# A change to a kernel

A Trainium2 kernel in raw Bass. Each change is traced through the code before it is run; then its result is given, and at the end why.

## The inputs

From the reference program:

~~~python
D_MODEL = 1024
BATCH = 1
SEQ = 256
DEPTH = 1
SC_WIDTH = D_MODEL
CONV_K = 3
GMLP_WIDTH = D_MODEL
GMLP_GROUPS = 8
GMLP_GROUP_DIM = GMLP_WIDTH // GMLP_GROUPS
CHUNK = 128
N_EXPERTS = 32
TOP_K = 4
D_FF = D_MODEL
SWIGLU_LIMIT = 7.0
SWIGLU_ALPHA = 1.702
MOE_BLOCK = 256
NORM_EPS = 1e-6
D_IN = 3 * SC_WIDTH + 2 * GMLP_WIDTH + 2 * D_MODEL
kernel_name = "hybrid_conv_gmlp_moe_adaln_trunk"
_drawn_inputs = setup_inputs
def setup_inputs(seed: int = 0) -> dict:
    key = jax.random.key(seed)
    ks = jax.random.split(key, 19)
    def nrm(k, shape, std):
        return jax.random.normal(k, shape, jnp.float32) * std
    return {
        "x": nrm(ks[0], (BATCH, SEQ, D_MODEL), 1.0),
        "c": nrm(ks[1], (BATCH, D_MODEL), 1.0),
        "w_ada": nrm(ks[2], (DEPTH, D_MODEL, 6 * D_MODEL), 0.5 * D_MODEL ** -0.5),
        "b_ada": nrm(ks[3], (DEPTH, 6 * D_MODEL), 0.1),
        "norm_mix_g": 1.0 + nrm(ks[4], (DEPTH, D_MODEL), 0.05),
        "w_in": nrm(ks[5], (DEPTH, D_MODEL, D_IN), D_MODEL ** -0.5),
        "conv_w": nrm(ks[6], (DEPTH, CONV_K, SC_WIDTH), CONV_K ** -0.5),
        "w_spatial": nrm(ks[7], (DEPTH, GMLP_GROUPS, CHUNK, CHUNK), CHUNK ** -0.5),
        "b_spatial": 1.0 + nrm(ks[8], (DEPTH, GMLP_GROUPS, CHUNK), 0.1),
        "ln_v_g": 1.0 + nrm(ks[9], (DEPTH, GMLP_WIDTH), 0.05),
        "w_out": nrm(ks[10], (DEPTH, D_MODEL, D_MODEL), D_MODEL ** -0.5),
        "norm_ffn_g": 1.0 + nrm(ks[11], (DEPTH, D_MODEL), 0.05),
        "router_w": nrm(ks[12], (DEPTH, D_MODEL, N_EXPERTS), D_MODEL ** -0.5),
        "router_b": nrm(ks[13], (DEPTH, N_EXPERTS), 0.01),
        "w_gate_up": nrm(ks[14], (DEPTH, N_EXPERTS, D_MODEL, 2 * D_FF), D_MODEL ** -0.5),
        "b_gate_up": nrm(ks[15], (DEPTH, N_EXPERTS, 2 * D_FF), 0.02),
        "w_down": nrm(ks[16], (DEPTH, N_EXPERTS, D_FF, D_MODEL), D_FF ** -0.5),
        "b_down": nrm(ks[17], (DEPTH, N_EXPERTS, D_MODEL), 0.02),
        "final_norm_g": 1.0 + nrm(ks[18], (D_MODEL,), 0.05),
    }
def setup_inputs(seed=0):
    import zlib
    import numpy as np
    out = dict(_drawn_inputs(seed))
    spreads = {}
    factors = {'b_spatial': 3.601, 'ln_v_g': 6.097, 'router_b': 11.754, 'b_gate_up': 8.0, 'b_down': 8.0}
    for name, (base, spread) in spreads.items():
        noise = np.random.default_rng([zlib.crc32(name.encode()), seed]).standard_normal(out[name].shape)
        drawn = base * np.exp(spread * noise) if base else spread * noise
        out[name] = __import__('jax').numpy.asarray(drawn.astype(out[name].dtype))
    for name, factor in factors.items():
        out[name] = (out[name] * factor).astype(out[name].dtype)
    return out
~~~

## The kernel

This version passes the check below. Parts that the changes do not touch are left out, as marked.

~~~python
import concourse.bass as bass
from concourse import mybir
from contextlib import ExitStack
def hybrid_trunk(nc, x_in, c_in, w_ada, b_ada, norm_mix_g, w_in, conv_w, w_spatial, b_spatial, ln_v_g,
                 w_out, norm_ffn_g, router_w, router_b, w_gate_up, b_gate_up, w_down, b_down,
                 final_norm_g, out):
    f32r = mybir.dt.float32r
    f32, i32, u32, bf16 = mybir.dt.float32, mybir.dt.int32, mybir.dt.uint32, mybir.dt.bfloat16
    ALU, ACT, AX = mybir.AluOpType, mybir.ActivationFunctionType, mybir.AxisListType
    ds = bass.ds
    P = 128
    DEPTH, D, D_IN = w_in.shape
    T = x_in.shape[1]
    E = router_w.shape[2]
    FF = w_down.shape[2]
    NG = w_spatial.shape[1]
    TOP_K = 4
    LIMIT, ALPHA, EPS = 7.0, 1.702, 1e-6
    TA = T // P
    KT = D // P
    HALF = 512
    NH = D // HALF
    CAP = 32
    MAXR = T // CAP
    NQ = P // CAP
    QC = D // NQ
# ... lines 27 to 29 left out
    QW = HALF // P
    assert DEPTH == 1 and T == 2 * P and D == 2 * HALF and FF == D and NG == KT and E == 32
    SC_X, SC_B, SC_C, U_, V_, GATE_A, GATE_B = range(7)
# ... lines 33 to 37 left out
    SPLITS = 2
# ... lines 39 to 45 left out
    split_units = [n for n, u in enumerate(units) if u[0] != "ada"]
# ... lines 47 to 50 left out
    with ctx:
        def sb(name, shape, dt=f32):
            return ctx.enter_context(nc.sbuf_tensor(name, shape, dt))
        def sem(name):
            return ctx.enter_context(nc.semaphore(name))
# ... lines 56 to 69 left out
        hT = sb("hT", [P, KT, T])
        mT = sb("mT", [P, KT, T])
        x_sb = sb("x_sb", [P, TA, D])
        HV = sb("HV", [P, TA, D])
        mod = sb("mod", [P, 3, HALF])
        EW = sb("EW", [P, 3 * HALF])
        b_gu = sb("b_gu", [P, HALF])
        ident = sb("ident", [P, P])
        iota = sb("iota", [P, CAP])
        pos = sb("pos", [P, TA, E])
        wts = sb("wts", [P, TA, E])
        cols = sb("cols", [P, 5 * KT])
        stat = sb("stat", [P, 64])
# ... lines 83 to 85 left out
        accA = tmp[:, 0:D].rearrange("p (t n) -> p t n", n=T)
        accB = tmp[:, D:2 * D].rearrange("p (t n) -> p t n", n=T)
        accC = tmp[:, 2 * D:3 * D].rearrange("p (t n) -> p t n", n=T)
        ws_nat = tmp[:, 0:D].rearrange("p (g s) -> p g s", g=NG)
        bs_all = tmp[:, 3 * D:4 * D].rearrange("p (g t) -> p g t", g=NG)
# ... lines 91 to 98 stand in the diff
        rb = late[:, 7 * P + E:7 * P + 2 * E]
        cT = late[:, 7 * P + 2 * E:7 * P + 2 * E + KT]
        shm = late[:, 7 * P + 2 * E + KT:7 * P + 2 * E + 2 * KT]
        scm = late[:, 7 * P + 2 * E + 2 * KT:7 * P + 2 * E + 3 * KT]
        sig = late[:, 8 * P:8 * P + HALF]
        stmp = late[:, 8 * P + HALF:8 * P + 2 * HALF]
        junk = [tmp[:, D:2 * D], tmp[:, 2 * D:3 * D]]
# ... lines 106 to 123 stand in the diff
            return slot(n, 2).rearrange("p (k n) -> p k n", k=KT)[:, rows_, :]
        PAIRS = SLOTS // 2
        GATE, UP, DOWN = range(3)
        TURN = PAIRS
# ... lines 128 to 136 left out
        SwT = work[:, 512:512 + T]
        hg = work[:, 768:768 + QC]
        hTg = work[:, 1024:1024 + QC].rearrange("p (q s) -> p q s", q=KQ)
        actT = work[:, 1280:1280 + QC].rearrange("p (q s) -> p q s", q=KQ)
        wts4 = work[:, 1280:1280 + TA * P].rearrange("p (a n) -> p a n", a=TA)
        sel = work[:, 1536:1536 + P].rearrange("p (j s) -> p j s", j=4)
        work2 = hT[:, :, :].rearrange("p k t -> p (k t)")
        yw = work2[:, 0:QC]
        yr = work2[:, QC:2 * QC]
        yp = work2[:, 2 * QC:2 * QC + PARTS * QC // 2].bitcast(bf16).rearrange("p (m n) -> p m n", m=PARTS)
        ST = work2[:, 4 * QC:4 * QC + T // 2].bitcast(bf16)
        gs, sg, ua = EW[:, 0:QC], EW[:, HALF:HALF + QC], EW[:, 2 * HALF:2 * HALF + QC]
        gfin = slot(block_slot(3 * (E - 2) + UP))[:, 0:D]
# ... lines 150 to 155 stand in the diff
        s_slot = [sem(f"s_slot{n}") for n in range(RING)]
        ada_used = sem("ada_used"); split_h = sem("split_h"); split_l = sem("split_l")
        c_ident = sem("c_ident"); c_iota = sem("c_iota"); c_late = sem("c_late"); pool_step = sem("pool_step")
        ws_masked = sem("ws_masked")
        dve_step = sem("dve_step")
        act_step = sem("act_step")
# ... lines 162 to 170 left out
        sec_act = sem("sec_act")
        sec_dve = sem("sec_dve")
        sp_done = sem("sp_done"); sp_used = sem("sp_used"); m_sum = sem("m_sum"); mh_ready = sem("mh_ready"); m_ready = sem("m_ready")
        hh_ready = sem("hh_ready"); hl_ready = sem("hl_ready")
# ... lines 175 to 181 stand in the diff
        wT_ready = sem("wT_ready"); table_ready = sem("table_ready"); y_zero = sem("y_zero"); pos_moved = sem("pos_moved"); over_ready = sem("over_ready")
        y_open = sem("y_open"); dn_zero = sem("dn_zero"); yw_ready = sem("yw_ready"); st_ready = sem("st_ready"); y_cut = sem("y_cut"); y_rest = sem("y_rest")
        s_block = [[sem(f"s_block{r}{q}") for q in range(4)] for r in range(PAIRS)]
        s_ready = sem("s_ready"); sw_ready = sem("sw_ready"); sel_ready = sem("sel_ready")
        gathered = sem("gathered"); hg_ready = sem("hg_ready"); hTg_done = sem("hTg_done")
# ... lines 187 to 196 left out
        out_v = w_out[0].rearrange("(k p) n -> p k n", p=P)
        gu_v = w_gate_up[0].rearrange("e (q k p) n -> e q p k n", k=2, p=P)
        dn_v = w_down[0].rearrange("e (q k p) n -> e q p k n", k=2, p=P)
        SS, VAR, STD, RST = 0, 4, 6, 8
# ... lines 201 to 206 stand in the diff
            return dve_order.index((h, s, b)) + 1
        act_order = [(h, s, b) for h in range(NH) for s in SECTIONS if s in (SC_C, GATE_A, U_, GATE_B) for b in range(2)]
        def act_bank(h, s, b):
            return act_order.index((h, s, b)) + 1
# ... lines 211 to 219 left out
        def part_of(t, c):
            k = KT // SPLITS
# ... lines 222 to 224 left out
        def _(sp):
            sp.dma_start(rows[4 * KT:5 * KT, :], c_in[0].rearrange("(k p) -> k p", p=P)).then_inc(s_rows, 16)
            sp.dma_start(rows[0:KT, :], norm_mix_g[0].rearrange("(k p) -> k p", p=P)).then_inc(s_rows, 16)
            sp.dma_start(rows[KT:4 * KT, :], conv_w[0].rearrange("j (k p) -> (j k) p", p=P)).then_inc(s_rows, 16)
            sp.dma_start(x_sb[:, :, :], x_in[0].rearrange("(a p) n -> p a n", p=P)).then_inc(s_x, 16)
            for n, (kind, s, h) in enumerate(units):
                if n >= RING:
                    m = n - RING
                    if m in ada_units:
                        sp.wait_ge(ada_used, ada_units.index(m) + 1)
                    else:
                        sp.wait_ge(split_l, SPLITS * (split_units.index(m) + 1))
# ... lines 237 to 243 left out
                if n == split_units[0]:
                    k = KT // SPLITS
                    sp.dma_start(dst[:, 0:k, :], src[:, 0:k, :]).then_inc(s_first, 16)
                    sp.dma_start(dst[:, k:KT, :], src[:, k:KT, :]).then_inc(s_slot[n % RING], 16)
                else:
                    sp.dma_start(dst, src).then_inc(s_slot[n % RING], 16)
                if n == split_units[1]:
                    sp.dma_start(ws_nat, w_spatial[0].rearrange("g t s -> t g s")).then_inc(s_ws, 16)
                    sp.dma_start(bs_all, b_spatial[0].partition_broadcast(P)).then_inc(s_bs, 16)
                    sp.dma_start(lng, ln_v_g[0].partition_broadcast(P)).then_inc(s_lng, 16)
                if n == split_units[3]:
                    for j in range(4):
                        sp.dma_start(mod[32 * j:32 * j + 32, 1:3, :], ba[j][1:3].partition_broadcast(32)).then_inc(s_bada_rest, 16)
                if n == split_units[5]:
                    gf = norm_ffn_g[0].rearrange("(j n) -> j n", j=NH)
                    for j in range(NH):
                        sp.dma_start(gffn[32 * j:32 * j + 32, :], gf[j].partition_broadcast(32)).then_inc(s_gffn, 16)
                    sp.dma_start(rw, router_w[0].rearrange("(k p) e -> p k e", p=P)).then_inc(s_rw, 16)
                    sp.dma_start(rb, router_b[0].partition_broadcast(P)).then_inc(s_rw, 16)
                    sp.dma_start(b_gu[:, :], b_gate_up[0].rearrange("e (j n) -> (e j) n", j=4)).then_inc(s_bgu, 16)
                    sp.wait_ge(cols_ready, 1)
                    sp.dma_start(b_dn[0:E, :], b_down[0]).then_inc(s_bdn, 16)
            def load(b, e, qs=range(4)):
                src = (gu_v[e, :, :, :, 0:FF], gu_v[e, :, :, :, FF:2 * FF], dn_v[e, :, :, :, :])[b % 3]
# ... lines 268 to 278 stand in the diff
            load(2, 0, (2, 3))
            load(3, 1, (0, 1))
            sp.wait_ge(mix_done, TA * NH)
            load(3, 1, (2, 3))
            load(4, 1)
            sp.wait_ge(table_ready, 1)
            load(1, 0, (3,))
            with sp.Fori(0, TURNS) as i:
                for b in range(PAIRS, PAIRS + 3 * TURN):
                    sp.wait_ge(released, 3 * TURN * i + b - PAIRS + 1)
                    load(b, TURN * i + b // 3)
            b = 3 * E - 1
            sp.wait_ge(released, b - PAIRS + 1)
            load(b, E - 1)
            sp.wait_ge(released, 3 * (E - 2) + UP + 1)
            sp.dma_start(gfin, final_norm_g[:].partition_broadcast(P)).then_inc(s_gfin, 16)
            for a in range(TA):
                sp.wait_ge(o_ready, NH * (a + 1))
                sp.dma_start(out[0, a * P:(a + 1) * P, :], x_sb[:, a, :]).then_inc(s_out, 16)
            sp.wait_ge(s_out, 16 * TA)
# ... lines 299 to 336 left out
        def _(act):
            A = nc.scalar.activation
            for j in range(4):
                act.dma_start(mod[32 * j:32 * j + 32, 0, :], ba[j][0].partition_broadcast(32)).then_inc(s_bada, 16)
            act.wait_ge(s_x, 16)
            for a in range(TA):
                A(junk[a], x_sb[:, a, :], ACT.Square, accum_out=stat[:, SS + a:SS + a + 1]).then_inc(x_sq, 1)
            act.wait_ge(x_var, 1)
            A(stat[:, STD:STD + TA], stat[:, VAR:VAR + TA], ACT.Sqrt).then_inc(x_std, 1)
            act.wait_ge(cols_ready, 1)
            A(cT, cols[:, 4 * KT:5 * KT], ACT.Silu).then_inc(silu_done, 1)
            def split_high(j, cs=range(SPLITS)):
                n = split_units[j]
                src = raw_slot(n).rearrange("p (k n) -> p k n", k=KT)
                for c in cs:
# ... lines 352 to 357 left out
                    A(part_of(wh[j % 2], c), part_of(src, c), ACT.Copy).then_inc(split_h, 1)
# ... lines 359 to 361 left out
            for k in range(KT // 2, KT):
                A(hf[:, k, :], B[k // 2][:, T * (k % 2):T * (k % 2) + T], ACT.Identity,
                  scale=scm[:, k:k + 1], bias=shm[:, k:k + 1]).then_inc(hT_act, 1)
            act.wait_ge(hT_dve, KT // 2)
            A(part_of(hh, 0), part_of(hf, 0), ACT.Copy).then_inc(hh_ready, 1)
            act.wait_ge(hT_act, KT // 2)
            A(part_of(hh, 1), part_of(hf, 1), ACT.Copy).then_inc(hh_ready, 1)
            split_high(0, (1,))
            split_high(1)
            for h in range(NH):
                split_high(2 + h)
                for a in range(TA):
                    act.wait_ge(v_done, NH * h + a + 1)
                    A(HV[:, a, h * HALF:(h + 1) * HALF], B[4 + 2 * h + a][:, :], ACT.Gelu,
                      accum_out=stat[:, VS + 2 * a + h:VS + 2 * a + h + 1]).then_inc(v_gelu, 1)
            act.wait_ge(v_mu, 1)
            for a in range(TA):
                A(junk[a], HV[:, a, :], ACT.Square, bias=stat[:, NMU + a:NMU + a + 1],
                  accum_out=stat[:, VSS + a:VSS + a + 1]).then_inc(v_sq, 1)
            act.wait_ge(v_var, 1)
            A(stat[:, VSTD:VSTD + TA], stat[:, VVAR:VVAR + TA], ACT.Sqrt).then_inc(v_std, 1)
            def m_high(h, b):
                act.wait_ge(m_sum, 2 * h + b + 1)
                A(mh[:, 4 * h + 2 * b:4 * h + 2 * b + 2, :], accB[:, 2 * b:2 * b + 2, :], ACT.Copy).then_inc(mh_ready, 1)
            for h in range(NH):
                for n, s in enumerate(SECTIONS):
                    for b in range(2):
# ... lines 389 to 397 left out
                        if s == SC_C:
# ... lines 399 to 402 left out
                            A(accA[:, 2 * b:2 * b + 2, :], bank.rearrange("p (t n) -> p t n", n=T), ACT.Copy).then_inc(sec_act, 1)
                        elif s == U_:
                            if h > 0:
                                act.wait_ge(m_sum, 2 * (h - 1) + b + 1)
                            A(accC[:, 2 * b:2 * b + 2, :], bank.rearrange("p (t n) -> p t n", n=T), ACT.Gelu).then_inc(sec_act, 1)
                        else:
# ... lines 409 to 413 left out
                                act.wait_ge(sec_dve, dve_bank(h, GATE_A, 1) if b == 0 else dve_bank(h, GATE_B, 0))
                            A(sig, bank, ACT.Sigmoid).then_inc(sec_act, 1)
                m_high(h, 1)
# ... lines 417 to 442 stand in the diff
                n = act.snap(rnd, min_val=0, max_val=ALL_ROUNDS)
                act.wait_ge(gmin_ready, n + 1)
                A(sg, gs, ACT.Sigmoid, scale=ALPHA).then_inc(sig_ready, 1)
                if not last:
                    act.wait_ge(gathered, n + 2)
                    A(hg, Db[:, 0:QC], ACT.Copy).then_inc(hg_ready, 1)
                act.wait_ge(actT_done, n + 1)
                A(actT, Xb[:, 0:QC].rearrange("p (q s) -> p q s", q=KQ), ACT.Copy).then_inc(actT_ready, 1)
                act.wait_ge(swT_done, n + 1)
                A(SwT, Ub[:, 0:T], ACT.Copy, accum_out=stat[:, WSL:WSL + 1]).then_inc(swT_ready, 1)
                act.wait_ge(down_done, n + 1)
                act.wait_ge(swT_ready, n + 2)
                A(yw, Db[:, 0:QC], ACT.Copy, scale=stat[:, WSL:WSL + 1]).then_inc(yw_ready, 1)
                act.reg_add(rnd, rnd, 1)
            def expert(e, last=False):
                more = act.value_load(rounds[0:1, ds(e, 1)], min_val=0, max_val=MAXR - 1)
# ... lines 459 to 462 left out
            act.wait_ge(table_ready, 1)
# ... lines 464 to 468 left out
            for h in range(NH):
                act.wait_ge(gf_done, h + 1)
                A(HV[:, 0, h * HALF:(h + 1) * HALF], B[4 + h][:, :], ACT.Copy).then_inc(gf_sb, 1)
            for n in range(TA * NH):
                act.wait_ge(x3_ready, n + 1)
                a, h = n // NH, n % NH
                A(EW[:, HALF * (n % 2):HALF * (n % 2) + HALF], x_sb[:, a, h * HALF:(h + 1) * HALF], ACT.Square,
                  accum_out=stat[:, SS3 + 2 * a + h:SS3 + 2 * a + h + 1]).then_inc(x3_sq, 1)
                act.wait_ge(x3_sq, n + 1)
                if n % NH == NH - 1:
                    act.wait_ge(x3_var, a + 1)
                    A(stat[:, STD3 + a:STD3 + a + 1], stat[:, VAR3 + a:VAR3 + a + 1], ACT.Sqrt).then_inc(x3_std, 1)
        @block.vector
        def _(dve):
            V = nc.vector
            steps = [0]
            def step(ins):
                steps[0] += 1
                ins.then_inc(dve_step, 1)
                dve.wait_ge(dve_step, steps[0])
            dve.wait_ge(x_sq, TA)
            V.tensor_scalar(stat[:, VAR:VAR + TA], stat[:, SS:SS + TA], 1.0 / D, EPS, ALU.mult, ALU.add).then_inc(x_var, 1)
            dve.wait_ge(x_std, 1)
            step(V.reciprocal(stat[:, RST:RST + TA], stat[:, STD:STD + TA]))
            for a in range(TA):
                V.tensor_scalar(HV[:, a, :], x_sb[:, a, :], stat[:, RST + a:RST + a + 1], None, ALU.mult).then_inc(xn_ready, 1)
# ... lines 495 to 497 left out
            V.tensor_copy(cond, cT.unsqueeze(2).broadcast_to([P, KT, 32])).then_inc(cond_ready, 1)
            def add_bias(i):
# ... lines 500 to 504 left out
                V.tensor_tensor(mod[:, i, :], B[7][:, :], mod[:, i, :], ALU.add).then_inc(mod_ready, 1)
# ... lines 506 to 510 left out
            V.scalar_tensor_tensor(scm.rearrange("p (j q) -> p j q", j=NH), mt[:, 2:4, :, 0], 1.0,
                                   cols[:, 0:KT].rearrange("p (j q) -> p j q", j=NH), ALU.add, ALU.mult).then_inc(scale_ready, 1)
# ... lines 513 to 534 left out
            V.tensor_scalar(stat[:, NMU:NMU + TA], stat[:, NMU:NMU + TA], -1.0 / D, None, ALU.mult).then_inc(v_mu, 1)
            dve.wait_ge(v_sq, TA)
            V.tensor_scalar(stat[:, VVAR:VVAR + TA], stat[:, VSS:VSS + TA], 1.0 / D, EPS, ALU.mult, ALU.add).then_inc(v_var, 1)
# ... lines 538 to 540 left out
            for a in range(TA):
                step(V.tensor_scalar(HV[:, a, :], HV[:, a, :], stat[:, NMU + a:NMU + a + 1],
                                     stat[:, VRST + a:VRST + a + 1], ALU.add, ALU.mult))
                V.tensor_tensor(HV[:, a, :], HV[:, a, :], lng, ALU.mult).then_inc(v_ready, 1)
# ... lines 545 to 551 left out
            for h in range(NH):
                for n, s in enumerate(SECTIONS):
                    for b in range(2):
# ... lines 555 to 561 left out
                        if s == SC_X:
# ... lines 563 to 566 left out
                            V.tensor_tensor(accA[:, two, :], accA[:, two, :], bank, ALU.mult).then_inc(sec_dve, 1)
# ... lines 568 to 574 left out
                        elif s == SC_B:
                            dve.wait_ge(sec_done, m + 1)
                            V.tensor_tensor(accB[:, two, :], accB[:, two, :], bank, ALU.mult).then_inc(sec_dve, 1)
                            dve.wait_ge(sec_dve, dve_bank(h, s, b))
                        elif s == GATE_A:
                            dve.wait_ge(sec_act, act_bank(h, s, b))
                            V.tensor_tensor(accB[:, two, :], accB[:, two, :], tiles(sig), ALU.mult).then_inc(sec_dve, 1)
                        elif s == U_:
                            c = 2 * h + b
                            dve.wait_ge(sp_done, c + 1)
                            bias = bs_all[:, 4 * h + 2 * b:4 * h + 2 * b + 2, :].unsqueeze(2).broadcast_to([P, 2, TA, P])
                            V.tensor_tensor(stmp.rearrange("p (t a n) -> p t a n", t=2, a=TA),
                                            B[6][:, :].rearrange("p (t a n) -> p t a n", t=2, a=TA), bias, ALU.add).then_inc(sp_used, 1)
                            dve.wait_ge(sp_used, c + 1)
                            dve.wait_ge(sec_act, act_bank(h, s, b))
                            step(V.tensor_tensor(accC[:, two, :], accC[:, two, :], tiles(stmp), ALU.mult))
                        elif s == GATE_B:
                            dve.wait_ge(sec_act, act_bank(h, s, b))
                            V.tensor_tensor(accC[:, two, :], accC[:, two, :], tiles(sig), ALU.mult).then_inc(sec_dve, 1)
                            dve.wait_ge(sec_dve, dve_bank(h, s, b))
                            V.tensor_tensor(accB[:, two, :], accB[:, two, :], accC[:, two, :], ALU.add).then_inc(m_sum, 1)
                    if s == U_:
# ... lines 597 to 637 stand in the diff
            for a in range(TA):
                step(V.max_index(topi[:, a, :], top[:, a, :], logits[:, a, :]))
            step(V.tensor_copy(topf, topi))
            oh = onehot.rearrange("p (a j) e -> p a j e", a=TA)
            for a in range(TA):
                step(V.tensor_tensor(oh[:, a], iota[:, 0:E].unsqueeze(1).broadcast_to([P, TOP_K, E]),
# ... lines 644 to 663 stand in the diff
                                    pos[:, a, ds(e, 1)], None, ALU.is_equal).then_inc(s_ready, 1)
            def select_weighted(e):
                for a in range(TA):
                    V.tensor_scalar(Sw[:, a, :].rearrange("p (g s) -> p g s", g=NQ), iota[:, :].unsqueeze(1).broadcast_to([P, NQ, CAP]),
                                    pos[:, a, ds(e, 1)], wts[:, a, ds(e, 1)], ALU.is_equal, ALU.mult).then_inc(sw_ready, 1)
            def select_bias(e):
                V.tensor_copy(sel, ident[:, ds(4 * e, 4)].unsqueeze(2).broadcast_to([P, 4, CAP])).then_inc(sel_ready, 1)
# ... lines 671 to 677 stand in the diff
            select_weighted(0)
            select_bias(0)
            dve.wait_ge(hTg_done, 1)
            V.tensor_copy(hTg, G[:, 0:QC].rearrange("p (q s) -> p q s", q=KQ)).then_inc(hTg_ready, 1)
            rnd = dve.alloc_register("dve_round")
            dve.reg_mov(rnd, 0)
            dve.wait_ge(table_ready, 1)
            def one_round(e, follower, last=False):
                n = dve.snap(rnd, min_val=0, max_val=ALL_ROUNDS)
                if not last:
                    dve.wait_ge(sw_ready, TA * n + TA)
                    V.tensor_scalar(pos[:, :, ds(e, 1)], pos[:, :, ds(e, 1)], -float(CAP), None, ALU.add).then_inc(pos_moved, 1)
                    dve.wait_ge(gathered, n + 1)
# ... lines 691 to 693 left out
                V.tensor_scalar(gs, G[:, 0:QC], LIMIT, None, ALU.min).then_inc(gmin_ready, 1)
                dve.wait_ge(sig_ready, n + 1)
                V.tensor_tensor(gs, gs, sg, ALU.mult).then_inc(gs_ready, 1)
                dve.wait_ge(up_done, n + 1)
                V.tensor_scalar(ua, Ub[:, 0:QC], LIMIT, -LIMIT, ALU.min, ALU.max).then_inc(clip_done, 1)
                dve.wait_ge(gs_ready, n + 1)
                dve.wait_ge(clip_done, n + 1)
                V.scalar_tensor_tensor(ua, ua, 1.0, gs, ALU.add, ALU.mult).then_inc(act_ready, 1)
                if not last:
                    dve.wait_ge(hTg_done, n + 2)
                    V.tensor_copy(hTg, G[:, 0:QC].rearrange("p (q s) -> p q s", q=KQ)).then_inc(hTg_ready, 1)
# ... lines 705 to 731 left out
            for a in range(TA):
                for g in range(NQ):
                    cs = slice(g * QC, (g + 1) * QC)
                    dve.wait_ge(gf_sb, NH if a else g * QC // HALF + 1)
                    step(V.tensor_tensor(HV[:, 1, cs], Yb[g][:, a * QC:(a + 1) * QC], HV[:, 0, cs], ALU.mult))
                    ins = V.tensor_tensor(x_sb[:, a, cs], x_sb[:, a, cs], HV[:, 1, cs], ALU.add)
# ... lines 738 to 742 left out
            for a in range(TA):
# ... lines 744 to 750 left out
                for h in range(NH):
                    cs = slice(h * HALF, (h + 1) * HALF)
# ... lines 753 to 755 left out
        def _(pe):
            M = nc.tensor.matmul
            TR = nc.tensor.transpose
            def arrived(n):
                pe.wait_ge(s_slot[n % RING], 16 * (n // RING + 1))
            def split_ready(j, k):
                if k % (KT // SPLITS) == 0:
                    pe.wait_ge(split_l, SPLITS * j + k // (KT // SPLITS) + 1)
# ... lines 764 to 769 left out
            TR(B[6][:, 0:5 * KT], rows, ident[0:5 * KT, 0:5 * KT]).then_inc(rowsT_done, 1)
# ... lines 771 to 797 left out
            for h in range(NH):
                if h == 0:
                    pe.wait_ge(scale_ready, 1)
                for c in range(SPLITS):
                    if h == 0:
                        pe.wait_ge(hl_ready, c + 1)
                    for a in range(TA):
# ... lines 805 to 808 left out
                        if c == SPLITS - 1:
                            t.then_inc(v_done, 1)
            pe.wait_ge(ws_masked, 1)
            for g in range(NG):
                t = TR(B[2 + g // 4][:, P * (g % 4):P * (g % 4) + P], ws_nat[:, g, :], ident[:, :])
            t.then_inc(wsT_done, 1)
            def spatial(c):
                if c == 0:
                    pe.wait_ge(v_ready, TA)
                    pe.wait_ge(v_gelu, TA * NH)
                else:
                    pe.wait_ge(sp_used, c)
                for g in (2 * c, 2 * c + 1):
                    for a in range(TA):
                        o = T * (g % 2) + P * a
                        t = M(B[6][:, o:o + P], HV[:, a, g * P:(g + 1) * P], wsT[:, g, :], start=True, stop=True)
                t.then_inc(sp_done, 1)
            for h in range(NH):
# ... lines 827 to 834 stand in the diff
                        if m >= 4 and m < 6:
                            pe.wait_ge(v_gelu, m - 3)
                        if m >= 6:
                            m0 = m - 6
# ... lines 839 to 843 left out
                        for tt in range(2):
                            for k in range(KT):
                                split_ready(j, k)
                                cs = slice(P * (2 * b + tt), P * (2 * b + tt) + P)
# ... lines 848 to 857 stand in the diff
            for h in range(NH):
                j = NH + NS * NH + h
                for ks in (range(0, KT - 2), range(KT - 2, KT)):
                    for a in range(TA):
                        for k in ks:
                            if h + a == 0 and k % 2 == 0:
                                pe.wait_ge(m_ready, k // 2 + 1)
                            split_ready(j, k)
                            ts = slice(a * P, (a + 1) * P)
                            t = product(B[TA * h + a][:, :], k, (mh[:, k, ts], ml[:, k, ts]), (wh[j % 2][:, k, :], wl[j % 2][:, k, :]))
                        if ks[-1] == KT - 1:
# ... lines 869 to 910 stand in the diff
                        t = M(Db[CAP * g:CAP * g + CAP, 0:QC], S[:, a, CAP * g:CAP * g + CAP], HV[:, a, g * QC:(g + 1) * QC],
                              start=(a == 0), stop=(a == TA - 1))
                t.then_inc(gathered, 1)
            def turn(dst, src, signal):
                for q in range(KQ):
                    t = TR(dst[:, P * q:P * q + P], src[:, P * q:P * q + P], ident[:, :])
                t.then_inc(signal, 1)
            def open_sum(g):
# ... lines 919 to 940 stand in the diff
            pe.reg_mov(rnd, 0)
            def stream(dst, src, b, uses, first):
                for k in range(KT):
                    if k % 2 == 0:
                        pe.wait_ge(s_block[b % PAIRS][k // 2], 16 * uses)
                    for g in range(NQ):
                        t = M(dst[CAP * g:CAP * g + CAP, 0:QC], src[:, k % KQ, CAP * (k // KQ):CAP * (k // KQ) + CAP],
                              w_half(block_slot(b), k)[:, g * QC:(g + 1) * QC], start=(first and k == 0), stop=(k == KT - 1))
                return t
            def bias(dst, j0):
                ts = [M(dst[CAP * g:CAP * g + CAP, 0:QC], sel[:, j0 + g // 2, :], b_gu[:, QC * (g % 2):QC * (g % 2) + QC],
                        start=True, stop=False) for g in range(NQ)]
                return ts[0]
            def scatter():
                for a in range(TA):
                    for m in range(PARTS):
                        for g in range(NQ):
# ... lines 958 to 961 left out
            def one_round(e, b, turns, done, last=False):
# ... lines 963 to 967 left out
                stream(G, hTg, b + GATE, uses[GATE], False).then_inc(gate_done, 1)
# ... lines 969 to 973 left out
                if not last:
                    pe.wait_ge(yw_ready, n + 1)
                    pe.wait_ge(s_ready, TA * n + 2 * TA)
# ... lines 977 to 984 left out
                if not last:
                    pe.wait_ge(hg_ready, n + 2)
# ... lines 987 to 992 left out
                stream(Db, actT, b + DOWN, uses[DOWN], True).then_inc(down_done, 1)
# ... lines 994 to 1034 left out
~~~

## The check

Each version is built for the chip and then run in the instruction-level simulator with its race detector on. The run must end, and the outputs must be finite and agree with the reference within bounds. A version can fail by a data race, a semaphore race, a deadlock, NaN or inf, wrong values, a read of memory that it has not written, or a refusal by the build. The simulator fills memory that was never written with NaN and refuses most reads of bytes that still belong to an earlier tile. The race detector takes semaphore waits and drains, with what follows from them, as order. Queue order serves between TensorE's matmuls and transposes, except in the row-tile case below; on another engine it does not order a compute instruction's write after an earlier compute instruction's read, whatever the distance. It also counts as data races, when nothing orders them, two engines on one PSUM bank and 32-partition quadrant, reads included; two matmuls from different row tiles of one tiling mode into one bank and quadrant; and two Pool instructions in which different Q7 cores both read or both write the same 16 partitions, the cores being counted from each operand's start partition. A wait on an engine's compute instruction covers its earlier compute instructions. Most reads of SBUF or PSUM bytes last written under another tensor's name are refused, padding included.

## Change 1, to the kernel above

~~~diff
--- before.py
+++ after.py
@@ -91,8 +91,8 @@
         wsT = tmp[:, 4 * D:5 * D].rearrange("p (g t) -> p g t", g=NG)
         lng = tmp[:, 5 * D:6 * D]
         late = tmp[:, 6 * D:8 * D]
-        below = late[:, 0:P]
-        ones = late[:, P:2 * P]
+        below = late[:, 0:P // 2].bitcast(bf16)
+        ones = late[:, P:P + P // 2].bitcast(bf16)
         rw = late[:, 3 * P:3 * P + KT * E].rearrange("p (k e) -> p k e", k=KT)
         cond = late[:, 5 * P:5 * P + KT * 32].rearrange("p (k r) -> p k r", k=KT)
         stack = late[:, 7 * P:7 * P + E]
@@ -106,18 +106,21 @@
         hf = tmp[:, D:3 * D].rearrange("p (k t) -> p k t", t=T)
         rows = EW[0:5 * KT, HALF:HALF + P]
         gffn = EW[0:64, 2 * HALF:3 * HALF]
+        gffn_all = EW[:, 2 * HALF:3 * HALF]
+        gate = [sig, stmp]
         b_dn = EW[:, 0:2 * HALF]
         part = EW[:, 2 * HALF:2 * HALF + T]
         wT = EW[:, 2 * HALF + T:2 * HALF + 2 * T]
         onehot = mod[:, 0, 0:8 * E].rearrange("p (n e) -> p n e", e=E)
         logits = mod[:, 0, 8 * E:10 * E].rearrange("p (a e) -> p a e", a=TA)
-        mask = mod[:, 0, 10 * E:12 * E].rearrange("p (a e) -> p a e", a=TA)
+        mask = mod[:, 0, 10 * E:11 * E].bitcast(bf16).rearrange("p (a e) -> p a e", a=TA)
         top = mod[:, 0, 12 * E:12 * E + 16].rearrange("p (a j) -> p a j", a=TA)
         topi = mod[:, 0, 12 * E + 16:12 * E + 32].bitcast(u32).rearrange("p (a j) -> p a j", a=TA)
         topf = mod[:, 0, 12 * E + 32:12 * E + 48].rearrange("p (a j) -> p a j", a=TA)
         topw = mod[:, 0, 12 * E + 48:12 * E + 56].rearrange("p (a j) -> p a j", a=TA)
         negm = mod[:, 0, 12 * E + 56:12 * E + 58]
         esum = mod[:, 0, 12 * E + 58:12 * E + 60]
+        shl = mod[:, 0, 12 * E + 64:13 * E + 64]
         over = mod[0:1, 0, 0:E * (MAXR - 1)].rearrange("p (e m) -> p e m", e=E)
         nover = mod[0:1, 0, E * (MAXR - 1):E * MAXR]
         def w_half(n, rows_):
@@ -150,6 +153,7 @@
         B = [ctx.enter_context(nc.psum_tensor(f"B{n}", [P, HALF], f32)) for n in range(8)]
         Yb = B[0:NQ]
         G, Ub, Db, Xb = B[4], B[5], B[6], B[7]
+        ranks = B[7][:, T:T + 3 * E]
         s_x = sem("s_x"); s_rows = sem("s_rows"); s_bada = sem("s_bada"); s_bada_rest = sem("s_bada_rest"); s_first = sem("s_first"); s_gffn = sem("s_gffn")
         s_ws = sem("s_ws"); s_bs = sem("s_bs"); s_lng = sem("s_lng"); s_rw = sem("s_rw")
         s_bgu = sem("s_bgu"); s_bdn = sem("s_bdn"); s_gfin = sem("s_gfin"); s_out = sem("s_out")
@@ -175,7 +179,7 @@
         mix_done = sem("mix_done"); gm_done = sem("gm_done"); gm_sb = sem("gm_sb")
         x2_ready = sem("x2_ready"); xs_ready = sem("xs_ready"); x2_sq = sem("x2_sq"); x2_var = sem("x2_var"); x2_std = sem("x2_std")
         fs_row = sem("fs_row"); fs_done = sem("fs_done"); fh_done = sem("fh_done")
-        h2_ready = sem("h2_ready"); h2T_done = sem("h2T_done"); h2T_act = sem("h2T_act"); h2T_dve = sem("h2T_dve")
+        fhT_done = sem("fhT_done"); fhT_ready = sem("fhT_ready"); shl_done = sem("shl_done"); h2_ready = sem("h2_ready"); h2T_done = sem("h2T_done"); h2T_act = sem("h2T_act"); h2T_dve = sem("h2T_dve")
         part_done = sem("part_done"); part_ready = sem("part_ready"); lg_done = sem("lg_done")
         top_ready = sem("top_ready"); exp_done = sem("exp_done"); mask_ready = sem("mask_ready")
         wts_ready = sem("wts_ready"); rank_done = sem("rank_done"); wT_done = sem("wT_done")
@@ -201,6 +205,7 @@
         VS, NMU, VSS, VVAR, VSTD, VRST = 10, 14, 16, 18, 20, 22
         SS2, VAR2, STD2, RST2 = 24, 30, 32, 34
         SS3, VAR3, STD3, RST3 = 36, 42, 44, 46
+        WARM = 49
         WSL = 48
         dve_order = [(h, s, b) for h in range(NH) for s in SECTIONS if s not in (SC_C, U_) for b in range(2)]
         def dve_bank(h, s, b):
@@ -268,11 +273,14 @@
                 for q in qs:
                     sp.dma_start(w_half(block_slot(b), slice(2 * q, 2 * q + 2)), src[q]).then_inc(s_block[b % PAIRS][q], 16)
             assert [n % RING for n in (NU - 3, NU - 2, NU - 1)] == [1, 2, 0]
+            sp.wait_ge(split_l, SPLITS * (len(split_units) - 2))
+            load(0, 0, (2, 3))
+            sp.wait_ge(sp_done, NG // 2)
+            load(1, 0, (2,))
             sp.wait_ge(split_l, SPLITS * (len(split_units) - 1))
-            load(0, 0, (2, 3))
             load(2, 0, (0, 1))
             sp.wait_ge(m_ready, NH * 2)
-            load(1, 0, (0, 1, 2))
+            load(1, 0, (0, 1))
             sp.wait_ge(split_l, SPLITS * len(split_units))
             load(0, 0, (0, 1))
             sp.wait_ge(mix_done, TA)
@@ -417,26 +425,32 @@
             split_high(len(split_units) - 1)
             for h in range(NH):
                 act.wait_ge(gm_done, h + 1)
-                A(HV[:, 0, h * HALF:(h + 1) * HALF], B[4 + h][:, :], ACT.Copy).then_inc(gm_sb, 1)
+                A(gate[h], B[4 + h][:, :], ACT.Copy).then_inc(gm_sb, 1)
+            A(stat[:, WARM:WARM + 1], stat[:, VVAR:VVAR + 1], ACT.Sqrt).then_inc(act_step, 1)
             for n in range(TA * NH):
                 act.wait_ge(x2_ready, n + 1)
                 a, h = n % TA, n // TA
-                A(sig if n % 2 else stmp, x_sb[:, a, h * HALF:(h + 1) * HALF], ACT.Square,
+                A(gffn_all, x_sb[:, a, h * HALF:(h + 1) * HALF], ACT.Square,
                   accum_out=stat[:, SS2 + 2 * a + h:SS2 + 2 * a + h + 1]).then_inc(x2_sq, 1)
                 act.wait_ge(x2_sq, n + 1)
+                if n == TA - 1:
+                    act.wait_ge(h2T_done, 1)
+                    for b in (0, 1):
+                        A(hT[:, 2 * b:2 * b + 2, :], B[b][:, :].rearrange("p (k t) -> p k t", t=T), ACT.Copy).then_inc(h2T_act, 1)
             act.wait_ge(x2_var, 1)
             A(stat[:, STD2:STD2 + TA], stat[:, VAR2:VAR2 + TA], ACT.Sqrt).then_inc(x2_std, 1)
             act.wait_ge(h2T_done, 2)
-            for b in (2, 3):
-                A(hT[:, 2 * b:2 * b + 2, :], B[b][:, :].rearrange("p (k t) -> p k t", t=T), ACT.Copy).then_inc(h2T_act, 1)
+            A(hT[:, 6:8, :], B[3][:, :].rearrange("p (k t) -> p k t", t=T), ACT.Copy).then_inc(h2T_act, 1)
+            act.wait_ge(part_done, 1)
+            A(part, B[6][:, 0:T], ACT.Copy).then_inc(part_ready, 1)
             act.wait_ge(top_ready, 1)
             for a in range(TA):
                 A(topw[:, a, :], top[:, a, 0:TOP_K], ACT.Exp, bias=negm[:, a:a + 1],
                   accum_out=esum[:, a:a + 1]).then_inc(exp_done, 1)
+            act.wait_ge(gathered, 1)
+            A(hg, Db[:, 0:QC], ACT.Copy).then_inc(hg_ready, 1)
             act.wait_ge(wT_done, 1)
             A(wT, B[7][:, 0:T], ACT.Copy).then_inc(wT_ready, 1)
-            act.wait_ge(gathered, 1)
-            A(hg, Db[:, 0:QC], ACT.Copy).then_inc(hg_ready, 1)
             rnd = act.alloc_register("act_round")
             act.reg_mov(rnd, 0)
             def one_round(last=False):
@@ -597,41 +611,44 @@
                         add_bias(1 + h)
                 m_low(h, 1)
             split_low(len(split_units) - 1)
+            dve.wait_ge(fhT_done, 1)
+            st_ = B[6][:, :].rearrange("p (q j r) -> p j q r", q=QW, j=4)
+            V.tensor_copy(shm.rearrange("p (j q) -> p j q", j=NH), st_[:, 2:4, :, 0]).then_inc(fhT_ready, 1)
             dve.wait_ge(s_gffn, 16 * NH)
             dve.wait_ge(mod_ready, 3)
             V.scalar_tensor_tensor(mod[0:64, 2, :], mod[0:64, 2, :], 1.0, gffn, ALU.add, ALU.mult).then_inc(fs_row, 1)
+            dve.wait_ge(fs_row, 1)
             for n in range(TA * NH):
                 a, h = n % TA, n // TA
                 cs = slice(h * HALF, (h + 1) * HALF)
                 dve.wait_ge(mix_done, n + 1)
                 dve.wait_ge(gm_sb, h + 1)
-                step(V.tensor_tensor(HV[:, 1, cs], B[n][:, :], HV[:, 0, cs], ALU.mult))
-                V.tensor_tensor(x_sb[:, a, cs], x_sb[:, a, cs], HV[:, 1, cs], ALU.add).then_inc(x2_ready, 1)
+                step(V.tensor_tensor(HV[:, a, cs], B[n][:, :], gate[h], ALU.mult))
+                V.tensor_tensor(x_sb[:, a, cs], x_sb[:, a, cs], HV[:, a, cs], ALU.add).then_inc(x2_ready, 1)
                 dve.wait_ge(x2_ready, n + 1)
-                if a == TA - 1:
-                    dve.wait_ge(fs_done, h + 1)
-                    for a2 in range(TA):
-                        V.tensor_tensor(HV[:, a2, cs], x_sb[:, a2, cs], B[6 + h][:, :], ALU.mult).then_inc(xs_ready, 1)
+                dve.wait_ge(fs_done, h + 1)
+                V.tensor_tensor(HV[:, a, cs], x_sb[:, a, cs], B[6 + h][:, :], ALU.mult).then_inc(xs_ready, 1)
+                if n == TA - 1:
+                    dve.wait_ge(shl_done, 1)
+                    step(V.tensor_tensor(shl, B[6][:, T + TA * E:T + TA * E + E], rb, ALU.add))
             dve.wait_ge(x2_sq, TA * NH)
             step(V.tensor_tensor(stat[:, VAR2:VAR2 + TA], stat[:, SS2:SS2 + 4:2], stat[:, SS2 + 1:SS2 + 4:2], ALU.add))
             V.tensor_scalar(stat[:, VAR2:VAR2 + TA], stat[:, VAR2:VAR2 + TA], 1.0 / D, EPS, ALU.mult, ALU.add).then_inc(x2_var, 1)
+            dve.wait_ge(h2T_done, 2)
+            V.tensor_copy(hT[:, 4:6, :], B[2][:, :].rearrange("p (k t) -> p k t", t=T)).then_inc(h2T_dve, 1)
             dve.wait_ge(x2_std, 1)
             step(V.reciprocal(stat[:, RST2:RST2 + TA], stat[:, STD2:STD2 + TA]))
-            for h in range(NH):
+            def h_norm(h, a):
                 cs = slice(h * HALF, (h + 1) * HALF)
                 dve.wait_ge(fh_done, h + 1)
-                for a in range(TA):
-                    dve.wait_ge(xs_ready, TA * h + a + 1)
-                    V.scalar_tensor_tensor(HV[:, a, cs], HV[:, a, cs], stat[:, RST2 + a:RST2 + a + 1], B[4 + h][:, :], ALU.mult, ALU.add).then_inc(h2_ready, 1)
-            dve.wait_ge(h2T_done, 1)
-            for b in (0, 1):
-                V.tensor_copy(hT[:, 2 * b:2 * b + 2, :], B[b][:, :].rearrange("p (k t) -> p k t", t=T)).then_inc(h2T_dve, 1)
-            dve.wait_ge(part_done, 1)
-            V.tensor_copy(part, B[4][:, 0:T]).then_inc(part_ready, 1)
+                V.scalar_tensor_tensor(HV[:, a, cs], HV[:, a, cs], stat[:, RST2 + a:RST2 + a + 1], B[4 + h][:, :], ALU.mult, ALU.add).then_inc(h2_ready, 1)
+            h_norm(0, 0)
+            h_norm(0, 1)
+            h_norm(1, 0)
             dve.wait_ge(lg_done, 1)
-            dve.wait_ge(s_rw, 32)
-            step(V.tensor_tensor(logits, B[5][:, 0:TA * E].rearrange("p (a e) -> p a e", a=TA),
-                                 rb.unsqueeze(1).broadcast_to([P, TA, E]), ALU.add))
+            for a in range(TA):
+                step(V.scalar_tensor_tensor(logits[:, a, :], B[6][:, T + a * E:T + (a + 1) * E], stat[:, RST2 + a:RST2 + a + 1],
+                                            shl, ALU.mult, ALU.add))
             for a in range(TA):
                 step(V.max(top[:, a, :], logits[:, a, :]))
             V.tensor_scalar(negm, top[:, :, 0], -1.0, None, ALU.mult).then_inc(top_ready, 1)
@@ -644,20 +661,16 @@
                                      topf[:, a, 0:TOP_K].unsqueeze(2).broadcast_to([P, TOP_K, E]), ALU.is_equal))
             for a in range(TA):
                 V.tensor_reduce(mask[:, a, :], oh[:, a].rearrange("p j e -> p e j"), AX.X, ALU.add).then_inc(mask_ready, 1)
+            h_norm(1, 1)
             dve.wait_ge(exp_done, TA)
             dve.wait_ge(mask_ready, TA)
             step(V.reciprocal(esum, esum))
             step(V.tensor_tensor(topw, topw, esum.unsqueeze(2).broadcast_to([P, TA, TOP_K]), ALU.mult))
             for a in range(TA):
                 step(V.tensor_tensor(oh[:, a], oh[:, a], topw[:, a, :].unsqueeze(2).broadcast_to([P, TOP_K, E]), ALU.mult))
-            for a in range(TA):
-                V.tensor_reduce(wts[:, a, :], oh[:, a].rearrange("p j e -> p e j"), AX.X, ALU.add).then_inc(wts_ready, 1)
-            dve.wait_ge(wts_ready, TA)
-            V.tensor_copy(wts4.rearrange("p a (r e) -> p a r e", e=E), wts[:, :, :].unsqueeze(2).broadcast_to([P, TA, P // E, E])).then_inc(wts_ready, 1)
             dve.wait_ge(rank_done, 1)
-            step(V.scalar_tensor_tensor(pos[:, :, :], B[6][:, 0:TA * E].rearrange("p (a e) -> p a e", a=TA), 1.0, mask, ALU.add, ALU.mult))
+            step(V.scalar_tensor_tensor(pos[:, :, :], ranks[:, 0:TA * E].rearrange("p (a e) -> p a e", a=TA), 1.0, mask, ALU.add, ALU.mult))
             step(V.tensor_scalar(pos[:, :, :], pos[:, :, :], -1.0, None, ALU.add))
-            dve.wait_ge(wts_ready, TA)
             def select(e):
                 for a in range(TA):
                     V.tensor_scalar(S[:, a, :].rearrange("p (g s) -> p g s", g=NQ), iota[:, :].unsqueeze(1).broadcast_to([P, NQ, CAP]),
@@ -671,7 +684,11 @@
             dve.wait_ge(c_iota, 1)
             dve.wait_ge(c_ident, 1)
             select(0)
-            step(V.scalar_tensor_tensor(over, B[6][0:1, TA * E:TA * E + E].unsqueeze(2).broadcast_to([1, E, MAXR - 1]), 1.0 / CAP,
+            for a in range(TA):
+                V.tensor_reduce(wts[:, a, :], oh[:, a].rearrange("p j e -> p e j"), AX.X, ALU.add).then_inc(wts_ready, 1)
+            dve.wait_ge(wts_ready, TA)
+            V.tensor_copy(wts4.rearrange("p a (r e) -> p a r e", e=E), wts[:, :, :].unsqueeze(2).broadcast_to([P, TA, P // E, E])).then_inc(wts_ready, 1)
+            step(V.scalar_tensor_tensor(over, ranks[0:1, TA * E:TA * E + E].unsqueeze(2).broadcast_to([1, E, MAXR - 1]), 1.0 / CAP,
                                         iota[0:1, 1:MAXR].unsqueeze(1).broadcast_to([1, E, MAXR - 1]), ALU.mult, ALU.is_gt))
             step(V.tensor_reduce(nover, over, AX.X, ALU.add))
             V.tensor_copy(rounds[:, :], nover).then_inc(table_ready, 1)
@@ -827,8 +844,8 @@
                 for i, s in enumerate(SECTIONS):
                     j = NH + NS * h + i
                     for b in range(2):
-                        if s == U_:
-                            spatial(2 * h + b)
+                        if s == U_ and b == 0:
+                            spatial(2 * h)
                         m = 2 * (NS * h + i) + b
                         if m == 2:
                             pe.wait_ge(wsT_ready, 2)
@@ -848,10 +865,22 @@
                                 t = product(B[m % 6][:, T * tt:T * tt + T], k, (wh[j % 2][:, k, cs], wl[j % 2][:, k, cs]),
                                             (hh[:, k, :], hl[:, k, :]))
                         t.then_inc(sec_done, 1)
+                    if s == U_:
+                        spatial(2 * h + 1)
                     if i < 4:
                         modulation(1 + h, i)
             def spread(dst, i, j, signal):
                 M(dst[:, :], ident[:, 32 * j:32 * j + 1].broadcast_to([P, P]), mod[:, i, :], start=True, stop=True).then_inc(signal, 1)
+            def turn_x(a, ks):
+                for k in ks:
+                    c = T * (k % 2) + P * a
+                    t = TR(B[k // 2][:, c:c + P], HV[:, a, k * P:(k + 1) * P], ident[:, :])
+                return t
+            def route(ks):
+                for k in ks:
+                    j = k % 4
+                    t = M(B[6][32 * j:32 * j + 32, 0:T], rw[:, k, :], hT[:, k, :], start=(k < 4), stop=(k >= 4))
+                return t
             pe.wait_ge(c_late, 1)
             pe.wait_ge(mod_ready, 2)
             pe.wait_ge(sec_act, act_bank(NH - 1, GATE_A, 1))
@@ -869,42 +898,51 @@
                             t.then_inc(mix_done, 1)
                     if h == 0 and ks[0] == 0:
                         pe.wait_ge(sec_act, act_bank(NH - 1, GATE_B, 1))
-                        pe.wait_ge(sp_used, NG // 2)
                         for i in range(NH):
                             spread(B[4 + i], 1, i, gm_done)
+                        pe.wait_ge(sp_used, NG // 2)
+                        for q in range(QW):
+                            t = TR(B[6][:, P * q:P * q + P], mod[:, 1, P * q:P * q + P], ident[:, :])
+                        t.then_inc(fhT_done, 1)
+                    if h == NH - 1 and ks[0] == 0:
+                        pe.wait_ge(xs_ready, TA)
+                        for a in range(TA):
+                            t = turn_x(a, range(KT // 2))
+                        t.then_inc(h2T_done, 1)
+                        pe.wait_ge(s_rw, 32)
+                        for k in range(KT):
+                            t = M(B[6][:, T + TA * E:T + TA * E + E], shm[:, k:k + 1].broadcast_to([P, P]), rw[:, k, :],
+                                  start=(k == 0), stop=(k == KT - 1))
+                        t.then_inc(shl_done, 1)
                 if h == 0:
                     pe.wait_ge(fs_row, 1)
+                    pe.wait_ge(fhT_ready, 1)
                     for i in range(NH):
                         spread(B[6 + i], 2, i, fs_done)
                     pe.wait_ge(gm_sb, NH)
                     for i in range(NH):
                         spread(B[4 + i], 1, 2 + i, fh_done)
-            pe.wait_ge(x2_ready, TA * NH)
-            for k in range(KT):
-                pe.wait_ge(h2_ready, TA if k < KT // 2 else TA * NH)
-                for a in range(TA):
-                    c = T * (k % 2) + P * a
-                    t = TR(B[k // 2][:, c:c + P], HV[:, a, k * P:(k + 1) * P], ident[:, :])
-                if k % 4 == 3:
-                    t.then_inc(h2T_done, 1)
-            pe.wait_ge(s_rw, 32)
-            pe.wait_ge(h2T_dve, 2)
-            for k in range(KT):
-                if k == 4:
-                    pe.wait_ge(h2T_act, 2)
-                j = k % 4
-                t = M(B[4][32 * j:32 * j + 32, 0:T], rw[:, k, :], hT[:, k, :], start=(k < 4), stop=(k >= 4))
-            t.then_inc(part_done, 1)
+            pe.wait_ge(h2T_act, 2)
+            pe.wait_ge(shl_done, 1)
+            route(range(0, 4))
+            for a in range(TA):
+                pe.wait_ge(xs_ready, TA + a + 1)
+                t = turn_x(a, range(KT // 2, KT))
+            t.then_inc(h2T_done, 1)
+            pe.wait_ge(h2T_dve, 1)
+            route((4, 5))
+            pe.wait_ge(h2T_act, 3)
+            route((6, 7)).then_inc(part_done, 1)
             pe.wait_ge(part_ready, 1)
             for a in range(TA):
-                t = M(B[5][:, a * E:(a + 1) * E], part[:, a * P:(a + 1) * P], stack, start=True, stop=True)
+                t = M(B[6][:, T + a * E:T + (a + 1) * E], part[:, a * P:(a + 1) * P], stack, start=True, stop=True)
             t.then_inc(lg_done, 1)
             pe.wait_ge(mask_ready, TA)
-            M(B[6][:, 0:E], below, mask[:, 0, :], start=True, stop=True)
-            M(B[6][:, E:2 * E], below, mask[:, 1, :], start=True, stop=False)
-            M(B[6][:, E:2 * E], ones, mask[:, 0, :], start=False, stop=True)
-            M(B[6][:, 2 * E:3 * E], ones, mask[:, 0, :], start=True, stop=False)
-            M(B[6][:, 2 * E:3 * E], ones, mask[:, 1, :], start=False, stop=True).then_inc(rank_done, 1)
+            M(ranks[:, 0:E], below, mask[:, 0, :], start=True, stop=True)
+            M(ranks[:, E:2 * E], below, mask[:, 1, :], start=True, stop=False)
+            M(ranks[:, E:2 * E], ones, mask[:, 0, :], start=False, stop=True)
+            M(ranks[:, 2 * E:3 * E], ones, mask[:, 0, :], start=True, stop=False)
+            M(ranks[:, 2 * E:3 * E], ones, mask[:, 1, :], start=False, stop=True).then_inc(rank_done, 1)
             def gather():
                 for a in range(TA):
                     for g in range(NQ):
@@ -919,22 +957,21 @@
                 for a in range(TA):
                     M(Yb[g][:, a * QC:(a + 1) * QC], wT[:, a * P:(a + 1) * P], b_dn[:, g * QC:(g + 1) * QC],
                       start=(a == 0), stop=True, skip_group_check=True)
+            pe.wait_ge(s_ready, TA)
+            pe.wait_ge(h2_ready, TA * NH)
+            gather()
             pe.wait_ge(wts_ready, TA + 1)
             for a in range(TA):
                 t = TR(B[7][:, a * P:(a + 1) * P], wts4[:, a, :], ident[:, :])
             t.then_inc(wT_done, 1)
+            pe.wait_ge(hg_ready, 1)
+            turn(G, hg, hTg_done)
             pe.wait_ge(wT_ready, 1)
             pe.wait_ge(s_bdn, 16)
             pe.wait_ge(dn_zero, 1)
-            open_sum(0)
-            open_sum(1)
+            for g in range(NQ):
+                open_sum(g)
             pe.wait_ge(table_ready, 1)
-            pe.wait_ge(s_ready, TA)
-            gather()
-            open_sum(2)
-            pe.wait_ge(hg_ready, 1)
-            turn(G, hg, hTg_done)
-            open_sum(3)
             pe.wait_ge(y_zero, 2)
             pe.wait_ge(s_bgu, 16)
             rnd = pe.alloc_register("pe_round")
~~~

### Trace

1. The diff in order.
- `below`, `ones` and `mask` become bf16 views; `gffn_all`, `gate = [sig, stmp]`, `shl` (mod row 0, columns 448 to 479) are new names.
- `ranks = B[7][:, T:T + 3 * E]` replaces the rank area in B[6].
- New semaphores are `fhT_done`, `fhT_ready` and `shl_done`; `WARM = 49` is a stat column.
- SP: the first expert loads are split and moved to `split_l`, `sp_done` and `m_ready`.
- Act: gates go to `gate[h]`, Square junk to `gffn_all`, B[0], B[1], B[3] are evacuated, and `part` comes from B[6].
- DVE: shift transposed into `shm`; x2 and xs per tile; B[2] evacuated; logits from unnormalised xs; h2 by `h_norm`; the `wts` block moved after `select(0)`.
- PE: `spatial(2h+1)` later, four transposes into B[6], `turn_x`, the shl product, `route`, ranks in B[7], gather before the wT transposes.

2. Space and overlap. `shl` starts at 12*32+64 = 448 and ends at 480, within 512; `esum` ends at 444. bf16 `mask` takes 32 words for 64 elements, which is [2, 32]. `below` takes 64 words for 128 elements. These fit. The Pool writes of `below` and `ones` are left out.

3. bf16 reduction. `V.tensor_reduce(mask[:, a, :], ..., AX.X, ALU.add)` now has a bf16 output. The values are 0 or 1, so they are exact. Whether the builder accepts the accumulation depends on a setting that might stand in the omitted lines 47 to 50. It remains an open risk and is not guessed at.

4. SP loads. `load(0, 0, (2, 3))` waits for `SPLITS * (len(split_units) - 2)`, which frees unit NU-3 in ring slot 1. `load(1, 0, (2,))` waits for `sp_done` 4, the last spatial product. The map in `block_slot` is left out; if block 1 covers `tmp`, q = 2 is `wsT` and `lng`, whose last reads precede `sp_done` 4. No fault is shown.

5. Does the later `spatial(2h+1)` deadlock? For h=0, PE issues spatial(0), section b=0, section b=1, then waits `sp_used` 1. DVE at U_, b=0 needs `sp_done` 1 and the Act bank, both supplied already. For h=1, spatial(3) waits `sp_used` 3, given by DVE at c=2. It closes.

6. Gates. Act writes `sig` and `stmp` after `m_high(h, 1)` waited `m_sum` 4. DVE read both before that increment, so the overwrite is ordered. `gffn_all` is written after `x2_ready` 1, which follows DVE's `wait_ge(fs_row, 1)`; the read of `gffn` is done.

7. Shift transpose. B[6] column P*q+32*j holds mod row 32j, feature P*q+p. `st_[:, 2:4, :, 0]` picks j=2,3, giving `shm[4(j-2)+q]`, the right order. PE waits `sp_used` 4 before writing B[6] and `fhT_ready` before the spread overwrites it. It closes.

8. First half of xs. n=0 reads B[0] and B[6]; n=1 reads B[1] and B[6]; `xs_ready` is then 2. PE waits `xs_ready` 2, transposes into B[0] and B[1], and writes shl into B[6] columns 320 to 351. All DVE reads of those banks are past. It closes.

9. Is DVE's read of shl finished before PE writes B[6] again? DVE does `dve.wait_ge(shl_done, 1)` and then reads `B[6][:, T + TA * E:T + TA * E + E]`. PE, after the remaining h=1 mix products, waits `h2T_act` 2 and its own `shl_done` 1, then `route(range(0, 4))` writes `B[6][32*j:32*j+32, 0:T]` on all four quadrants. `h2T_act` 2 follows `x2_ready` 2 and `h2T_done` 1, neither of which comes after the shl read. The `xs_ready` 2 wait also precedes that read. Nothing orders the DVE read with the PE write; columns differ, but bank and quadrants are the same. The Trainium skill's PSUM page says a TensorE write and a VectorE read on one bank and quadrant collide even at different addresses. This is a race.

10. Second half of xs. PE runs `pe.wait_ge(xs_ready, TA + a + 1)` and `turn_x(a, range(KT // 2, KT))`.
- a=0: wait for 3, meaning DVE has finished n=2, which read B[2]. `turn_x(0, 4..7)` writes B[2] for k=4,5 and B[3] for k=6,7, at columns 0:128 and 256:384.
- DVE n=3 is a=1, h=1: `V.tensor_tensor(HV[:, a, cs], B[n][:, :], gate[h], ALU.mult)` reads all of B[3]. Its only waits are `mix_done` 4 and `gm_sb` 2.
- `xs_ready` 3 comes before that read on DVE, and PE waits 4 only for a=1.
So PE may overwrite B[3] while its mix result for the second tile is still needed. It is a second race, on the same bytes this time.

11. Later B[6] uses. `route` ends, Act reads B[6] into `part` after `part_done`, and PE waits `part_ready` before the logits products. DVE reads those after `lg_done`. B[3] is evacuated by Act after `h2T_done` 2, and B[2] by DVE after the same count. `route((4, 5))` waits `h2T_dve` 1 and `route((6, 7))` waits `h2T_act` 3. These close.

12. Are B[7] ranks safe? PE writes them after `mask_ready` 2, past the xs reads of B[7]. DVE reads `ranks` for `pos`, runs `select(0)`, raises `wts_ready` to 3 with the wts4 copy, and only then reads `ranks[0:1, TA * E:TA * E + E]` for `over`. PE waits `s_ready` 2, `h2_ready` 4 and `wts_ready` 3, all raised before that read, then transposes into `B[7][:, a * P:(a + 1) * P]`. PE waits `table_ready` only after `open_sum`. The `over` read on quadrant 0 and the transpose have no order. Act's read of `B[7][:, 0:T]` after `wT_done` can likewise meet the `over` read. Moving ranks out of B[6] created this third race.

13. Values and HV. Logits are rst times (xs·rw) plus shift·rw plus rb, equal to the old product up to rounding. `h_norm` rewrites HV halves: h=0 after `x2_sq` 4, whose chain is behind PE's `h2T_done` 1; `h_norm(1, 0)` follows DVE's wait for `h2T_done` 2. The transposes have finished reading HV. It closes.

14. Weighing. The route write against the shl read in B[6] is unordered on every schedule and comes earliest in program order. The B[3] overwrite follows within a few instructions, and the B[7] conflict comes third. The semaphore chains contain no cycle. The bf16 reduction is the only rival, as a possible build refusal that the printed lines cannot settle. The forecast is a data race through a PSUM bank.

Verdict before the run: it fails with a data race (chance of passing: 4 in 100).

### Result

The version was refused by the build.

~~~text
ValueError: Not accumulating in float32! This might be a precision bug. Fix or silence `with nc.allow_low_precision(reason=...):`
  line 1069, in kernel: hybrid_trunk(nc, *args)
  line 495, in hybrid_trunk: @block.vector
  line 663, in _: V.tensor_reduce(mask[:, a, :], oh[:, a].rearrange("p j e -> p e j"), AX.X, ALU.add).then_inc(mask_ready, 1)
~~~

## Trying a fix

Step 3 names it: line 663 reduces with `ALU.add` into bf16 `mask`, "Not accumulating in float32!". The repair sums into float32 `logits`, dead after `max_index`, then copies to `mask`. Steps 9, 10 and 12 name three PSUM races the refusal hides; they are mended too.

~~~diff
--- before.py
+++ after.py
@@ -661,5 +661,6 @@
                                      topf[:, a, 0:TOP_K].unsqueeze(2).broadcast_to([P, TOP_K, E]), ALU.is_equal))
             for a in range(TA):
-                V.tensor_reduce(mask[:, a, :], oh[:, a].rearrange("p j e -> p e j"), AX.X, ALU.add).then_inc(mask_ready, 1)
+                step(V.tensor_reduce(logits[:, a, :], oh[:, a].rearrange("p j e -> p e j"), AX.X, ALU.add))
+                V.tensor_copy(mask[:, a, :], logits[:, a, :]).then_inc(mask_ready, 1)
             h_norm(1, 1)
             dve.wait_ge(exp_done, TA)
@@ -688,7 +689,7 @@
                 V.tensor_reduce(wts[:, a, :], oh[:, a].rearrange("p j e -> p e j"), AX.X, ALU.add).then_inc(wts_ready, 1)
             dve.wait_ge(wts_ready, TA)
-            V.tensor_copy(wts4.rearrange("p a (r e) -> p a r e", e=E), wts[:, :, :].unsqueeze(2).broadcast_to([P, TA, P // E, E])).then_inc(wts_ready, 1)
             step(V.scalar_tensor_tensor(over, ranks[0:1, TA * E:TA * E + E].unsqueeze(2).broadcast_to([1, E, MAXR - 1]), 1.0 / CAP,
                                         iota[0:1, 1:MAXR].unsqueeze(1).broadcast_to([1, E, MAXR - 1]), ALU.mult, ALU.is_gt))
+            V.tensor_copy(wts4.rearrange("p a (r e) -> p a r e", e=E), wts[:, :, :].unsqueeze(2).broadcast_to([P, TA, P // E, E])).then_inc(wts_ready, 1)
             step(V.tensor_reduce(nover, over, AX.X, ALU.add))
             V.tensor_copy(rounds[:, :], nover).then_inc(table_ready, 1)
@@ -925,7 +926,8 @@
             pe.wait_ge(h2T_act, 2)
             pe.wait_ge(shl_done, 1)
+            pe.wait_ge(xs_ready, TA + 1)
             route(range(0, 4))
             for a in range(TA):
-                pe.wait_ge(xs_ready, TA + a + 1)
+                pe.wait_ge(xs_ready, TA * NH)
                 t = turn_x(a, range(KT // 2, KT))
             t.then_inc(h2T_done, 1)
~~~

The sum is now float32, and 0 and 1 copy exactly to bf16. `xs_ready` 3 follows the `shl` read, `xs_ready` 4 the B[3] read, and `ranks` is read for `over` before `wts_ready` 3. DVE needs no later PE work for these counts, so no cycle arises. `over` overlays `onehot`, whose readers `wts_ready` 2 has covered. The remaining risk is the left-out Pool writes of bf16 `below` and `ones`, and left-out waits. Chance of passing: 77 in 100.

The patched version passed the check.

The run confirms that the build accepts the patched version and that the check finds no fault; it was not run on a chip. The patch cures the fault for the check, since the sum is now formed in float32. The two reductions stay and now write float32 `logits`; two copies to bf16 `mask` are added. Steps 9, 10 and 12 were mended unseparated, so no hunk is proven alone. Waiting `TA * NH` gives up tile 0's early turn into B[2], which `xs_ready` 3 already allows; only `k` 6 and 7 need 4.

## Why change 1 failed

The rule comes from the message: an additive `tensor_reduce` must accumulate in float32 unless it stands under `nc.allow_low_precision`. The float32 view of `mask` protected this line before the change. No value would have been lost: each column of `oh` over `TOP_K` holds zeros and, with distinct top indices, at most a single 1.0. The check goes by operation and dtype, not by values.

On a chip. The build refuses this version, so no program exists and nothing reaches a chip.

The trace in hindsight. Step 3 reached the right line, then set it aside: acceptance "depends on a setting that might stand in the omitted lines 47 to 50". A permission was supposed possible without evidence. The printed code gives no ground for it: `mask` was float32 before, the change is what made an `ALU.add` reduction write bf16, and the diff adds no such permission. The check counts a refusal by the build as a failure, though it does not name this rule. Step 14 also ranked by program order of the races, although a build refusal comes before any race can be simulated, so its forecast of a data race as the result was wrong.

The three races of steps 9, 10 and 12 hold by the printed code but were not run in the failing version. The patched version has none of them. PE waits for `xs_ready` 3 before `route(range(0, 4))` and for `xs_ready` 4 before the second-half turns, and DVE reads `ranks` for `over` before the `wts4` copy raises `wts_ready` to 3.

To carry over. When a change narrows a buffer to bf16, look at each instruction that writes it: an additive `tensor_reduce` into it that does not stand under `nc.allow_low_precision` is refused by the builder even where the sums are exact, and that refusal precedes any race.
